# A change to a kernel

A Trainium2 kernel in Tile. Each change is traced through the code before it is run; then its result is given, and at the end why.

## The inputs

From the reference program:

~~~python
D_MODEL = 1024
BATCH = 1
SEQ = 512
DEPTH = 2
N_MIXERS = 2
N_LAYERS_A = (DEPTH + 1) // 2
N_LAYERS_B = DEPTH // 2
MLA_HEADS = 8
QK_NOPE = 128
QK_ROPE = 64
V_DIM = 128
Q_LORA = 384
KV_LORA = 256
ROPE_THETA = 10000.0
SWA_HEADS = 16
SWA_KV_HEADS = 4
SWA_HEAD_DIM = 64
WINDOW = 128
D_FF = 4 * D_MODEL
BLOCK_Q = 128
EPS = 1e-6
DEPTH_2 = 1
HEAD_DIM = 64
HEADS_PER_GROUP = 4
DILATED_GROUPS = ((128, 1), (512, 4), (2048, 16))
N_GROUPS = len(DILATED_GROUPS)
N_ATTN_HEADS = N_GROUPS * HEADS_PER_GROUP
ATTN_WIDTH = N_ATTN_HEADS * HEAD_DIM
ATTN_OUT_WIDTH = HEADS_PER_GROUP * HEAD_DIM
ROT_DIM = HEAD_DIM // 4
ROPE_THETA_2 = 500000.0
BLOCK = 128
POOL_WINDOWS = (2, 4, 8, 16)
POOL_GROUP_WIDTH = 128
POOL_WIDTH = len(POOL_WINDOWS) * POOL_GROUP_WIDTH
N_BRANCHES = 2
IN_WIDTH = 3 * ATTN_WIDTH + POOL_WIDTH + N_BRANCHES * D_MODEL
D_FF_2 = 2816
RMS_EPS = 1e-6
_drawn_inputs = setup_inputs
def setup_inputs(seed=0):
    out = dict(first_inputs(seed))
    for name, value in second_inputs(seed + 1).items():
        if name != "x":
            out[name + "_2"] = value
    return out
def setup_inputs(seed=0):
    import zlib
    import numpy as np
    out = dict(_drawn_inputs(seed))
    spreads = {}
    factors = {'g_mix': 5.706,
     'mla_g_q': 8.0,
     'mla_g_kv': 8.0,
     'swa_b_qkv': 8.0,
     'swa_sinks': 15.22,
     'swa_b_o': 8.0,
     'ffn1_norm_2': 6.457,
     'mix_norm_2': 6.213,
     'pool_scale_2': 18.306,
     'ffn2_norm_2': 25.495,
     'final_norm_2': 7.423}
    for name, (base, spread) in spreads.items():
        noise = np.random.default_rng([zlib.crc32(name.encode()), seed]).standard_normal(out[name].shape)
        drawn = base * np.exp(spread * noise) if base else spread * noise
        out[name] = __import__('jax').numpy.asarray(drawn.astype(out[name].dtype))
    for name, factor in factors.items():
        out[name] = (out[name] * factor).astype(out[name].dtype)
    return out
~~~

## The kernel

This version passes the check below. Parts that the changes do not touch are left out, as marked.

~~~python
from contextlib import ExitStack
import numpy as np
import concourse.bass as bass
import concourse.tile as tile
from concourse import mybir
from concourse._compat import with_exitstack
F32 = mybir.dt.float32
F32R = mybir.dt.float32r
I32 = mybir.dt.int32
AF = mybir.ActivationFunctionType
ALU = mybir.AluOpType
PSUM = bass.MemoryType.PSUM
T = 512
D = 1024
ND = D // 128
NB = T // 128
EPS = 1e-6
FULL = slice(0, T)
HALVES = (slice(0, T // 2), slice(T // 2, T))
# ... lines 20 to 22 left out
MLA_SCALE = 192.0 ** -0.5
POOL_WINDOWS = (2, 4, 8, 16)
RESIDUES = (1, 4, 4)
FF1_GROUPS = (8, 8, 8, 4, 4)
FF2_GROUPS = (6, 6, 6, 4)
_COLS = [
    ("b_ada", 96), ("g_mix", 16), ("g_mlp", 16), ("g_q", 3), ("g_kv", 2),
# ... lines 30 to 33 left out
_n = 0
for _name, _w in _COLS:
    _AT[_name] = (_n, _n + _w)
    _n += _w
NCOLS = _n
def _natural(t, r):
    return t if r == 1 else t.rearrange("p (l r) -> p l r", r=r)
def _strided(t, r):
    return t if r == 1 else t.rearrange("p (r l) -> p l r", r=r)
def _tokens(t, b, r):
    if r == 1:
        return t[:, b * 128:b * 128 + 128]
    return t.rearrange("p (l r) -> p r l", r=r)[:, b]
class _Kernel:
    def __init__(self, ctx, tc, a, out, probe=None):
        self.nc, self.tc, self.a, self.out = tc.nc, tc, a, out
        self.sb = ctx.enter_context(tc.tile_pool(name="sb", bufs=1))
# ... lines 51 to 57 stand in the diff
        self.gains = {}
        self.weight_low = tc.nc.gpsimd
        self.bg = []
        self.jobs = []
    def tile(self, tag, shape=(128, T), dtype=F32, bufs=None):
        self.n += 1
        return self.sb.tile(list(shape), dtype, name=f"{tag}_{self.n}", tag=tag, bufs=bufs or self.bufs.get(tag, 1))
    def const(self, name, shape, dtype=F32):
        return self.sb.tile(list(shape), dtype, name=name, tag=name, bufs=1)
    def psum(self, tag, shape=(128, T)):
        self.n += 1
        return self.ps.tile(list(shape), F32, name=f"{tag}_{self.n}", tag=tag, bufs=2)
    def col(self, name, i=0, n=1):
        lo = _AT[name][0] + i
        return self.cols[:, lo:lo + n]
    def high(self, h, v, scale=None):
        if scale is None:
            self.nc.scalar.copy(h, v)
# ... lines 76 to 82 stand in the diff
    def pair(self, tag, shape=(128, T)):
        return self.tile(tag, shape, F32R), self.tile(tag, shape, F32R)
    def fpair(self, i):
        return self.pair("HA" if i < 5 else "HB")
    def mpair(self, i):
        return self.pair(("M1", "M1", "M1", "M1", "M2", "M2", "M2", "M2", "M3", "M3", "M3", "M4", "M4", "M4")[i % 14])
    def load(self, src, k, c):
        w = self.tile("raw", (128, 1024))[:, :k * c]
        self.nc.sync.dma_start(w if len(src.shape) == 2 else w.rearrange("p (k c) -> p k c", c=c), src)
        return w.rearrange("p (k c) -> p k c", c=c)
    def wsplit(self, w, shape):
        k, c = shape
        h, l = (self.tile(tag, (128, 1024), F32R)[:, :k * c].rearrange("p (k c) -> p k c", c=c) for tag in ("wh", "wl"))
        self.high(h, w)
        self.weight_low.tensor_tensor(out=l, in0=w, in1=h.bitcast(F32), op=ALU.subtract)
        return h, l
    def weight(self, src, k, c=128):
        return self.wsplit(self.load(src, k, c), (k, c))
    def mm(self, out, lhsT, rhs, start, stop):
        self.nc.tensor.matmul(out, lhsT, rhs, start=start, stop=stop, skip_group_check=True)
    def mm3(self, out, wpair, xpair, start, stop):
        (wh, wl), (xh, xl) = wpair, xpair
        self.mm(out, wh, xh, start, False)
        self.mm(out, wh, xl, False, False)
        self.mm(out, wl, xh, False, stop)
    def product(self, out, w, xs, sl=FULL):
        n = len(xs)
        for k, (xh, xl) in enumerate(xs):
            self.mm3(out[:, sl], (w[0][:, k], w[1][:, k]), (xh[:, sl], xl[:, sl]), k == 0, k == n - 1)
    def products(self, todo, xs, halves):
        ws = [(self.weight(*src), self.psum(tag)) for src, tag in todo]
        for sl in HALVES if halves else (FULL,):
            for w, ps in ws:
                self.product(ps, w, xs, sl)
        return [ps for _, ps in ws]
    def push(self, job, first=False):
        self.jobs.insert(0 if first else len(self.jobs), job)
        return job
    def feed(self, n):
        while n and self.jobs:
            if next(self.jobs[0], None) is None:
                self.jobs.pop(0)
            else:
                n -= 1
    def until(self, job):
        while job in self.jobs:
            self.feed(1)
    def product_job(self, src, xs, done, tag="mm"):
        w = self.weight(src, len(xs))
        ps = self.psum(tag)
        for k, x in enumerate(xs):
# ... lines 134 to 136 left out
            yield True
    def partial_job(self, src, xs, js, update, tag="mm"):
        n = len(xs)
        for j in js:
            h, l = self.weight(src[j], n, 1024 // n)
            for c in range(8 // n):
                ps = self.psum(tag)
                cs = slice(c * 128, c * 128 + 128)
                for k, x in enumerate(xs):
                    self.mm3(ps, (h[:, k, cs], l[:, k, cs]), x, k == 0, k == n - 1)
                    if k == n - 1:
                        update(j * (8 // n) + c, ps, FULL)
                    yield True
    def rsqrt(self, v, n):
        nc = self.nc
        y = self.tile("nr_y", (128, 8), bufs=2)[:, :n]
        t = self.tile("nr_t", (128, 8))[:, :n]
        nc.vector.tensor_scalar(out=t.bitcast(I32), in0=v.bitcast(I32), scalar1=1, scalar2=None, op0=ALU.logical_shift_right)
        nc.vector.tensor_scalar(out=y.bitcast(I32), in0=t.bitcast(I32), scalar1=-1, scalar2=0x5F3759DF, op0=ALU.mult, op1=ALU.add)
        for _ in range(3):
            nc.vector.scalar_tensor_tensor(out=t, in0=y, scalar=-0.5, in1=y, op0=ALU.mult, op1=ALU.mult)
            nc.vector.tensor_tensor(out=t, in0=t, in1=v, op=ALU.mult)
            self.newton = nc.vector.scalar_tensor_tensor(out=y, in0=t, scalar=1.5, in1=y, op0=ALU.add, op1=ALU.mult)
        return y
    def square_sum(self, xs, sl=FULL, scale=None, tag="t1"):
        nc = self.nc
        w = sl.stop - sl.start
        s = self.tile(tag)[:, :w]
        for i, x in enumerate(xs):
            q = s if i == 0 else self.tile("t0")[:, :w]
            nc.scalar.activation(q, x[:, sl], AF.Square, scale=1.0 if scale is None else scale[:, i:i + 1])
            if i:
                nc.vector.tensor_tensor(out=s, in0=s, in1=q, op=ALU.add)
        return s
    def columns(self, s):
        ps = self.psum("aux")
        nb = s.shape[1] // 128
        for b in range(nb):
            self.mm(ps[:, b:b + 1], s[:, b * 128:b * 128 + 128], self.ones, True, True)
        return ps[:, :nb]
    def rms(self, sums, n):
        w = sums.shape[1]
        v = self.tile("nr_v", (128, 8))[:, :w]
        self.nc.vector.tensor_scalar(out=v, in0=sums, scalar1=1.0 / n, scalar2=EPS, op0=ALU.mult, op1=ALU.add)
        return self.rsqrt(v, w)
    def norm(self, xs, n, sl=FULL):
        return self.rms(self.columns(self.square_sum(xs, sl)), n)
    def spread(self, r, nb, rows=128):
        ps = self.psum("aux")
# ... lines 186 to 201 stand in the diff
        b = self.col("b_ada", layer * 48 + j)
        start = b
        at = 0
        for w in ws[:len(ws) - shared]:
            n = w.shape[1]
            nc.vector.tensor_tensor_reduce(
                out=w, in0=w, in1=self.cond[:, at:at + n], scale=1.0, scalar=start, op0=ALU.mult, op1=ALU.add, accum_out=m
            )
            start = m
            at += n
        if shared:
            w = ws[-1]
            part = self.tile("part", (128, 1), bufs=4)
            nc.gpsimd.tensor_tensor(out=w, in0=w, in1=self.cond[:, at:], op=ALU.mult)
            nc.scalar.activation(w, w, AF.Copy, accum_out=part)
            nc.vector.tensor_tensor(out=m, in0=start, in1=part, op=ALU.add)
# ... lines 218 to 226 stand in the diff
        return self.mod[layer][:, j:j + 1]
    def modulated(self, i, layer, which, rsb, out, sl=FULL):
        nc = self.nc
        key = layer, which, i
        if key not in self.gains:
            g = self.tile("G", (128, 1), bufs=10)
            gname = "g_mix" if which == 1 else "g_mlp"
            nc.vector.scalar_tensor_tensor(
                out=g, in0=self.mods(layer, f"sc{which}", i), scalar=1.0, in1=self.col(gname, layer * 8 + i),
                op0=ALU.add, op1=ALU.mult,
            )
            self.gains[key] = g
        sh = self.mods(layer, f"sh{which}", i)
        t = self.tile("t2")[:, :sl.stop - sl.start]
        nc.vector.scalar_tensor_tensor(out=t, in0=self.x[i][:, sl], scalar=self.gains[key], in1=rsb, op0=ALU.mult, op1=ALU.mult)
        h, l = out[0][:, sl], out[1][:, sl]
        nc.scalar.activation(h, t, AF.Identity, bias=sh)
        nc.vector.scalar_tensor_tensor(out=l, in0=t, scalar=sh, in1=h.bitcast(F32), op0=ALU.add, op1=ALU.subtract)
    def gained(self, i, gain, out, sl=FULL):
        h, l, x = out[0][:, sl], out[1][:, sl], self.x[i][:, sl]
        self.high(h, x, scale=gain)
        self.nc.vector.scalar_tensor_tensor(out=l, in0=x, scalar=gain, in1=h.bitcast(F32), op0=ALU.mult, op1=ALU.subtract)
    def mod_norm(self, layer, which):
        hs = []
        def step(sl):
            if not hs:
                hs.extend(self.fpair(i) for i in range(ND))
            rsb = self.spread(self.norm(self.x, D, sl), 2)
            for i in range(ND):
                self.modulated(i, layer, which, rsb, hs[i], sl)
        return hs, step
    def setup(self):
        nc, a = self.nc, self.a
        self.cols = self.const("cols", (128, NCOLS))
        nc.sync.dma_start(self.cols, a["cols"])
        self.cond = self.tile("cond", (128, D))
        nc.sync.dma_start(self.cond, a["c"].partition_broadcast(128))
        self.mod = [self.const(f"mod{l}", (128, 48)) for l in range(2)]
        self.x = []
        for i in range(ND):
            x = self.tile("x")
            nc.sync.dma_start(x, a["xT"][i])
            self.x.append(x)
        nc.scalar.activation(self.cond, self.cond, AF.Silu)
        self.ones = self.const("ones", (128, 1))
        nc.vector.memset(self.ones, 1.0)
        self.ones_r = self.const("ones_r", (128, 1), F32R)
        nc.scalar.copy(self.ones_r, self.ones)
        self.ada_ws = []
        self.bg = [(0, j + i) for i in range(8) for j in (8, 0)]
# ... lines 277 to 279 left out
        self.pos = self.tile("M3", (128, T // 2), I32)
# ... lines 281 to 283 left out
    def rope_tables(self):
        nc = self.nc
        g = nc.vector
        ang, k, t = (self.tile("M3", (128, T // 2)) for _ in range(3))
# ... lines 288 to 296 left out
        for c in (c1, c2, c3):
            g.tensor_scalar(out=t, in0=k, scalar1=magic, scalar2=-c, op0=ALU.subtract, op1=ALU.mult)
            g.tensor_tensor(out=r, in0=r, in1=t, op=ALU.add)
        pi = float(np.nextafter(np.float32(np.pi), np.float32(0)))
        def wrap(v, sign):
            g.tensor_scalar(out=t, in0=v, scalar1=sign * pi, scalar2=-sign * two_pi, op0=ALU.is_gt if sign > 0 else ALU.is_lt, op1=ALU.mult)
            g.tensor_tensor(out=v, in0=v, in1=t, op=ALU.add)
# ... lines 304 to 306 left out
        g.tensor_scalar(out=q, in0=r, scalar1=float(np.pi / 2), scalar2=None, op0=ALU.add)
# ... lines 308 to 310 left out
        self.cos, self.sin = self.tile("tab"), self.tile("tab")
        for out, v, scale in ((self.sin, r, self.col("sin_sign")[0:64]), (self.cos, q, 1.0)):
            for h, sl in enumerate(HALVES):
                rows = slice(h * 64, h * 64 + 64)
                for lo in (0, 64):
                    to = slice(lo, lo + 64)
                    nc.scalar.activation(out[to, sl], v[rows], AF.Sin, scale=scale)
    def rotate(self, out, v, cos, sin, engine=None):
        nc = self.nc
        engine = engine or nc.vector
        sw = self.tile("t1")
        for lo, hi in ((0, 32), (32, 0), (64, 96), (96, 64)):
            nc.scalar.copy(sw[lo:lo + 32], v[hi:hi + 32])
        engine.tensor_tensor(out=out, in0=v, in1=cos, op=ALU.mult)
        engine.tensor_tensor(out=sw, in0=sw, in1=sin, op=ALU.mult)
        engine.tensor_tensor(out=out, in0=out, in1=sw, op=ALU.add)
    def stacked(self, v):
        t0, t1 = self.pair("qs")
        for t, own, other in ((t0, slice(0, 64), slice(64, 128)), (t1, slice(64, 128), slice(0, 64))):
            self.high(t[own], v[own])
            self.low(t[other], v[own], t[own])
        return t0, t1
    def heads(self, v, tag, r=1):
        h, l = self.pair(tag)
        s = _natural(v, r)
        self.high(_strided(h, r), s)
        self.low(_strided(l, r), s, _strided(h, r))
        return h, l
    def scores(self, out, q, k, e, qs, ks):
        rows = slice(e * 64, e * 64 + 64)
        (qh, ql), (kh, kl) = q, k
        self.mm(out, qh[rows, qs], kh[rows, ks], True, False)
        self.mm(out, qh[rows, qs], kl[rows, ks], False, False)
        self.mm(out, ql[rows, qs], kh[rows, ks], False, True)
    def mla(self):
        nc, a = self.nc, self.a
# ... lines 347 to 353 stand in the diff
            self.ada_sum(*self.ada_ws[1])
        for i in range(ND):
            wh, wl = self.weight(a["mla_in"][i], 1, 768)
            if i < ND - 1:
                self.ada_ahead(2)
                with self.tc.issue_after(newton.ins):
                    for e, w in enumerate(self.ada_ws[-2:]):
                        self.ada_sum(*w, e)
            xp = self.fpair(i)
            self.modulated(i, 0, 1, rsb, xp)
# ... lines 364 to 434 stand in the diff
                    wh, wl = (w[:, k, 256:512] for w in ws[p, 1])
                    self.mm(ps[:, b % 2], ch[:, tok], wh, k == 0, False)
                    self.mm(ps[:, b % 2], ch[:, tok], wl, False, False)
                    self.mm(ps[:, b % 2], cl[:, tok], wh, False, k == 1)
                vs[p].append((vh[:, b % 2], vl[:, b % 2]))
# ... lines 440 to 506 stand in the diff
    def mla_scores(self, qn, qr, kn, krp, scales, e, out):
        nc = self.nc
        nm = self.tile("nm", (128, NB), bufs=4)
        rw = self.tile("rw", (128, NB), bufs=4)
        t = [self.tile(tag) for tag in (("M2", "M2", "M4") if e else ("P", "P", "P"))]
        ps_ = [t[0][:, :128], t[1], t[0][:, 128:], t[2]]
        out.append((ps_, rw))
        for i in range(NB):
            n = (i + 1) * 128
            qs = slice(i * 128, i * 128 + 128)
            ps = self.psum("s")
            self.mm(ps[:, :n], qn[0][:, qs], kn[0][:, :n], True, False)
            self.mm(ps[:, :n], qn[0][:, qs], kn[1][:, :n], False, False)
            self.mm(ps[:, :n], qn[1][:, qs], kn[0][:, :n], False, False)
            self.mm(ps[:, :n], qr[:, qs], krp[0][:, :n], False, False)
            self.mm(ps[:, :n], qr[:, qs], krp[1][:, :n], False, True)
            s, m = self.tile("t1"), nm[:, i:i + 1]
            nc.vector.tensor_tensor_reduce(
                out=s[:, :n], in0=ps[:, :n], in1=self.mask[:, 384 - i * 128:512], scale=scales[:, i:i + 1],
                scalar=3e38, op0=ALU.add, op1=ALU.min, accum_out=m,
            )
            nc.scalar.activation(ps_[i][:, :n], s[:, :n], AF.Exp, scale=-1.0, bias=m, accum_out=rw[:, i:i + 1])
            yield
    def mla_turned(self, ps_, parts_tag, out):
        nc = self.nc
        parts = [
            (self.tile(parts_tag or "ph", (128, n), F32R), self.tile(parts_tag or "pl", (128, n), F32R))
            for n in (512, 512, 256)
        ]
        out.append(parts)
# ... lines 537 to 540 left out
        ):
            pt = self.psum("aux", (128, 4, 128))
            for at, (i, j) in enumerate(blocks):
# ... lines 544 to 546 left out
            for m, at, n in to:
                self.split(parts[m][0][:, at:at + n], parts[m][1][:, at:at + n], pt[:, lo:lo + n])
                lo += n
            yield
    def mla_values(self, parts, rw, v):
        nc = self.nc
        nc.vector.reciprocal(rw, rw)
        rb = self.tile("t2")
        nc.scalar.copy(rb, self.spread(rw, NB))
        ops = self.psum("acc")
        for j in range(NB):
            n = T - j * 128
            at = (0, 0, 0, 384)[j]
            ph, pl = parts[(0, 1, 2, 1)[j]]
# ... lines 561 to 565 left out
    def partial(self, src, xs, js, update):
        n = len(xs)
        for j in js:
            h, l = self.weight(src[j], n, 1024 // n)
            for c in range(8 // n):
                ps = self.psum("acc")
                cs = slice(c * 128, c * 128 + 128)
                self.product(ps, (h[:, :, cs], l[:, :, cs]), xs)
                update(j * (8 // n) + c, ps, FULL)
    def tail(self, src, xs, update, after):
        self.weight_low = self.nc.vector
        ws = []
# ... lines 578 to 585 left out
                    h, l = self.tile("ph", (128, 4, 128), F32R), self.tile("pl", (128, 4, 128), F32R)
# ... lines 587 to 594 left out
    def add(self, n, y, sl, gate):
        x = self.x[n][:, sl]
        self.nc.vector.scalar_tensor_tensor(out=x, in0=y, scalar=gate, in1=x, op0=ALU.mult, op1=ALU.add)
    def mlp(self, layer, hs, after):
        nc, a = self.nc, self.a
        self.weight_low = nc.vector
        mids = []
        def mid(ps):
            r = self.tile("t0")
# ... lines 604 to 607 left out
        def gated(n, ps, sl):
            self.add(n, ps[:, sl], sl, self.mods(layer, "gt2", n))
        k = 0
        for g, n in enumerate(FF1_GROUPS):
            src = [(a["ff1"][layer * 32 + k + j], ND) for j in range(n)]
            if g == 0:
                for ps in self.products(list(zip(src[:3], ("mm", "mm", "s"))), hs, True):
                    mid(ps)
                src = src[3:]
# ... lines 617 to 619 left out
            last = g == len(FF1_GROUPS) - 1
            xs, src = mids[k:k + n], a[f"ff2_{layer}_{g}"]
# ... lines 622 to 633 left out
    def swa(self, hs):
        nc, a = self.nc, self.a
        self.weight_low = nc.gpsimd
# ... lines 637 to 648 left out
        def gated(n, ps, sl):
            self.add(n, ps[:, sl], sl, self.mods(1, "gt1", n))
        ks = [biased(first[c], self.col("b_k", c), "M3") for c in range(2)]
        v = []
        for _ in self.value_job(hs, a["swa_v"], 1, None, rows[:, 0:256], "M4", v):
# ... lines 654 to 666 left out
            bias = self.tile("tab", (128, 256))
# ... lines 668 to 676 left out
        with self.tc.manual_schedule(engines={mybir.EngineType.PE}):
            job = query(1)
            head = scores(0, 0)
            self.feed(2)
            for n in range(16):
                c, e = n // 2, n % 2
                p, rw = head
                pts = self.band_turned(p)
                self.feed(1)
                if n < 15:
                    if e:
                        self.until(job)
                        if c < 6:
                            job = query(c + 2)
# ... lines 691 to 693 left out
                    of = self.tile("rb")
                r = self.tile("t2")[0:64]
# ... lines 696 to 704 left out
        hs, after = self.mod_norm(1, 2)
        self.tail(a["swa_o"][6:8], o[6:], gated, after)
        return hs
    def value_job(self, hs, src, res, rs, bias, tag, v, ptag="mm"):
        nc = self.nc
        ws = [self.weight(src[i], 4, 256) for i in range(2)]
        ps = [self.psum(ptag, (128, 2, 256)) for _ in range(2)]
# ... lines 712 to 729 left out
    def band_scores(self, q, k, e, bias, scale, first, stats, tag, width=256):
        nc = self.nc
        nm, rw = stats
        tiles = [
            (self.psum("s", (128, 2, width)), self.tile(tag, (128, 2, width)), self.tile("t1", (128, 2, width))) for _ in range(2)
        ]
        for i in (0, 2, 1, 3):
# ... lines 737 to 744 left out
            with self.tc.high_priority(20):
# ... lines 746 to 749 left out
                nc.scalar.activation(
                    p[:, i % 2, width - n:], s[:, i % 2, width - n:], AF.Exp, scale=-1.0, bias=nm[:, i:i + 1],
                    accum_out=rw[:, i:i + 1],
                )
        return [tiles[i // 2][1][:, i % 2] for i in range(NB)]
    def weighted(self, out, v, j, kv, p, start, stop):
        cs = slice(kv * 64, kv * 64 + 64)
# ... lines 757 to 759 left out
    def band_turned(self, ps_):
        nc = self.nc
        pts = []
        for jj in range(2):
            pt = self.psum("aux", (128, 2, 256))
            ph, pl = self.tile("ph", (128, 2, 256), F32R), self.tile("pl", (128, 2, 256), F32R)
# ... lines 766 to 784 left out
    def block_turned(self, ps_):
# ... lines 786 to 788 left out
        ph, pl = self.tile("ph", (128, NB, 128), F32R), self.tile("pl", (128, NB, 128), F32R)
# ... lines 790 to 796 left out
    def ffn_first(self):
# ... lines 798 to 801 left out
        hs, rb = [], []
        def step(sl):
            if not hs:
                hs.extend(self.fpair(i) for i in range(ND))
                rb.append(self.tile("rb"))
# ... lines 807 to 822 left out
    def gained_norm(self, gname, columns=None):
        hs, rb = [], []
        def step(sl):
            if not hs:
                hs.extend(self.fpair(i) for i in range(ND))
                rb.append(self.tile("rb"))
# ... lines 829 to 835 left out
    def ffn(self, hs, rb, which, after):
        nc, a = self.nc, self.a
        self.weight_low = nc.vector
        rb = rb[0]
# ... lines 840 to 843 left out
        for g, n in enumerate(FF2_GROUPS):
            for j in range(k, k + n):
                src = [(a[f"{which}_w1"][j], ND), (a[f"{which}_w3"][j], ND)]
# ... lines 847 to 853 left out
                t, u = self.tile("t0"), self.tile("t1")
# ... lines 855 to 860 left out
            last = g == len(FF2_GROUPS) - 1
            xs, src = mids[k:k + n], a[f"{which}_w2_{g}"]
# ... lines 863 to 871 left out
    def mix_norm(self):
        nc = self.nc
        r = self.const("r_mix", (128, 8))
        hs, rb, norm = self.gained_norm("mix_norm", r)
        def step(sl):
            norm(sl)
            if sl.stop == T:
                ps = self.psum("aux")[:, :NB]
                for b in range(NB):
                    self.mm(ps[:, b:b + 1], _tokens(rb[0][0:1], b, 4), self.ones[0:1], True, True)
                nc.vector.tensor_copy(r[:, NB:], ps)
        return hs, r, rb, step
    def mixer(self, hs, r, rb):
        nc, a = self.nc, self.a
        rb = rb[0]
        self.weight_low = nc.vector
        first = self.products([((a[f"mix_{n}"][c], ND), t) for n, c, t in (("k", 0, "mm"), ("k", 1, "mm"), ("q", 0, "s"))], hs, True)
        cos, sin = self.tile("tab"), self.tile("tab")
        for t, src in ((cos, a["cos2"]), (sin, a["sin2"])):
            nc.sync.dma_start(t, src)
            nc.vector.tensor_tensor(out=t, in0=t, in1=rb, op=ALU.mult)
# ... lines 893 to 897 left out
        ks, vs, qs, jobs = {}, {g: [] for g in range(3)}, {}, {}
        tags = ("M1", "M2", "M1")
        stats = [[self.tile(f"st{g}{w}", (128, NB, 4)) for w in "ml"] for g in range(3)]
        def turned(ps, tag, g):
            t = self.tile("t0")
            self.rotate(t, ps, cos, sin)
            return self.heads(t, tag, RESIDUES[g])
        def keys(g, c):
            def done(ps):
                ks[g, c] = turned(ps, tags[g], g)
            jobs["k", g, c] = self.push(self.product_job((a["mix_k"][2 * g + c], ND)[0], hs, done))
        def values(g, ptag="mm"):
            at = 0 if RESIDUES[g] == 1 else 4
            job = self.value_job(hs, a["mix_v"][2 * g:2 * g + 2], RESIDUES[g], lambda b: r[:, at + b:at + b + 1], None, tags[g], vs[g], ptag)
            jobs["v", g] = self.push(job)
        def query(g, c):
            def done(ps):
                qs[g, c] = turned(ps, "qs", g)
            jobs["q", g, c] = self.push(self.product_job(a["mix_q"][2 * g + c], hs, done))
        def need(*job):
            if job in jobs:
                self.until(jobs[job])
        def scores(n):
            g, c, e = n // 4, n // 2 % 2, n % 2
            need("k", g, c)
            need("q", g, c)
            st = [s[:, :, 2 * c + e] for s in stats[g]]
            bias = masks[:, 0:256] if g == 0 else masks[:, 128 + 128 * g:256 + 128 * g]
# ... lines 926 to 932 stand in the diff
        with self.tc.manual_schedule(engines={mybir.EngineType.PE}):
            values(0, "acc")
            ks[0, 0] = turned(first[0], "M1", 0)
            qs[0, 0] = turned(first[2], "qs", 0)
            ks[0, 1] = turned(first[1], "M1", 0)
# ... lines 938 to 944 stand in the diff
            values(1)
            query(1, 1)
            need("v", 0)
            self.feed(4)
            head = scores(0)
            self.feed(2)
            for n in range(12):
                g, c, e = n // 4, n // 2 % 2, n % 2
                pts = self.block_turned(head) if g else self.band_turned(head)
                self.feed(2)
                if n < 11:
                    head = scores(n + 1)
                need("v", g)
                ops = self.block_values(pts, vs[g], 2 * c + e) if g else self.band_values(pts, vs[g], 2 * c + e)
                if e == 0:
                    og.append(self.tile("M3"))
                res = RESIDUES[g]
# ... lines 962 to 968 stand in the diff
                    query(2, 1)
                if n == 7:
                    self.pools(hs, rb, yp, lambda: gate(3, "M2"))
                    for i in range(4, 9):
                        gate(i, "M2")
                self.feed(12)
            o = self.combine(og, stats)
            for i in range(9, 2 * ND):
                gate(i, "M3" if i < 15 else "M1")
            self.feed(1000)
        merged = []
        def plain(n, ps, sl):
            x = self.x[n][:, sl]
            nc.vector.tensor_tensor(out=x, in0=x, in1=ps[:, sl], op=ALU.add)
        yp = [yp[g] for g in range(4)]
        for n in range(ND):
            w = self.weight(a["branches"][n], 6)
            s = gates[2 * n:2 * n + 2]
            for c, (lo, hi, xs) in enumerate(((0, 2, o), (2, 6, yp))):
                ps = self.psum("s")
                self.product(ps, (w[0][:, lo:hi], w[1][:, lo:hi]), xs)
                nc.scalar.activation(s[c], s[c], AF.Sigmoid)
                nc.vector.tensor_tensor(out=s[c], in0=s[c], in1=ps, op=ALU.mult)
            nc.vector.tensor_tensor(out=s[0], in0=s[0], in1=s[1], op=ALU.add)
            h, l = self.fpair(n)
            self.split(h, l, s[0])
            merged.append((h, l))
            if n >= 4:
                self.partial(a["mix_out"][0:4], merged[:4], [n - 4], plain)
        hs, rb, after = self.gained_norm("ffn2_norm")
        self.tail(a["mix_out"][4:8], merged[4:], plain, after)
        return hs, rb
    def combine(self, og, stats):
        nc = self.nc
        sel = self.tile("tv", (4, 2, 128), F32R)
        t = self.tile("t0", (4, 2, 128))
        nc.sync.dma_start(t, self.a["sel"])
        nc.scalar.copy(sel, t)
        rows = []
        for g, res in enumerate(RESIDUES):
            self.feed(1)
            pair = []
            for st in stats[g]:
                ps = self.psum("aux")
                for b in range(NB):
                    nc.tensor.transpose(ps[:4, b * 128:b * 128 + 128], st[:, b], self.ident)
                w = self.tile("M1")[0:4]
                nc.vector.tensor_copy(_natural(w, res), _strided(ps[:4], res))
                pair.append(w)
            rows.append(pair)
        mn, z = self.tile("M1")[0:4], self.tile("M1")[0:4]
# ... lines 1020 to 1030 left out
        parts = []
# ... lines 1032 to 1034 left out
            h, l = self.tile("ph", (4, T), F32R), self.tile("pl", (4, T), F32R)
# ... lines 1036 to 1038 left out
        for c in range(2):
            acc = None
# ... lines 1041 to 1053 left out
    def pools(self, hs, rb, out, last):
        nc, a = self.nc, self.a
        parts = {}
        def means(g, ps):
            win = POOL_WINDOWS[g]
            p = self.tile("t0")
# ... lines 1060 to 1066 left out
            d = self.tile("P")
# ... lines 1068 to 1072 left out
            parts[g] = self.tile("ph", (128, T), F32R), self.tile("pl", (128, T), F32R)
# ... lines 1074 to 1087 left out
        ps = self.psum("mm")
# ... lines 1089 to 1091 left out
    def finish(self, sl):
        nc = self.nc
        r = self.spread(self.norm(self.x, D, sl), 2)
        for i in range(0, ND, 2):
            y = self.tile("M1", (128, 2, T // 2))
            for c in range(2):
                nc.vector.scalar_tensor_tensor(
                    out=y[:, c], in0=self.x[i + c][:, sl], scalar=self.col("final_norm", i + c), in1=r, op0=ALU.mult, op1=ALU.mult
                )
            nc.sync.dma_start(self.out[i:i + 2, :, sl].rearrange("c p t -> p c t"), y)
    def run(self):
# ... lines 1103 to 1105 left out
        hs1, after = self.mod_norm(1, 1)
# ... lines 1107 to 1110 left out
        hs1, rb, after = self.ffn_first()
        self.mlp(1, hs, after)
        hs, r, rb2, after = self.mix_norm()
# ... lines 1114 to 1128 left out
def _lay(x, c, positions, w_ada, b_ada, g_mix, g_mlp, mla_w_dq, mla_g_q, mla_w_uq, mla_w_dkv,
# ... lines 1130 to 1140 left out
    heads = np.arange(16).reshape(2, 2, 4).transpose(0, 2, 1).reshape(16)
# ... lines 1142 to 1200 left out
    same = (i % 4 == j % 4) & (j <= i)
# ... lines 1202 to 1204 left out
    cos, sin = np.ones((2, 64, T), f), np.zeros((2, 64, T), f)
# ... lines 1206 to 1228 left out
~~~

## The check

Each version is built for the chip and then run in the instruction-level simulator with its race detector on. The run must end, and the outputs must be finite and agree with the reference within bounds. A version can fail by a data race, a semaphore race, a deadlock, NaN or inf, wrong values, a read of memory that it has not written, or a refusal by the build. The simulator fills memory that was never written with NaN and refuses most reads of bytes that still belong to an earlier tile. Tile gives a tile its slot at its first write; tiles of one tag take their slots in the order in which the code first writes them, while other ready work may be reordered; a deadlock over slots is found when the kernel is built. The race detector takes semaphore waits and drains, with what follows from them, as order. Queue order serves between TensorE's matmuls and transposes, except in the row-tile case below; on another engine it does not order a compute instruction's write after an earlier compute instruction's read, whatever the distance. It also counts as data races, when nothing orders them, two engines on one PSUM bank and 32-partition quadrant, reads included; two matmuls from different row tiles of one tiling mode into one bank and quadrant; and two Pool instructions in which different Q7 cores both read or both write the same 16 partitions, the cores being counted from each operand's start partition. A wait on an engine's compute instruction covers its earlier compute instructions. Most reads of SBUF or PSUM bytes last written under another tensor's name are refused, padding included.

## Change 1, to the kernel above

~~~diff
--- before.py
+++ after.py
@@ -51,7 +51,7 @@
         self.ps = ctx.enter_context(tc.tile_pool(name="ps", bufs=1, space=PSUM))
         self.probe = probe or (lambda name, tiles: None)
         self.bufs = {
-            "x": 8, "HA": 10, "HB": 6, "M1": 8, "M2": 8, "M3": 6, "M4": 6, "raw": 4, "ada": 2, "wh": 3, "wl": 3,
+            "x": 8, "HA": 10, "HB": 6, "M1": 8, "M2": 8, "M3": 6, "M4": 6, "raw": 3, "ada": 2, "wh": 3, "wl": 3,
             "t0": 2, "t1": 2, "t2": 2, "P": 3, "ph": 3, "pl": 3, "qs": 4, "tab": 2, "rb": 2,
         }
         self.n = 0
@@ -76,7 +76,7 @@
         else:
             self.nc.scalar.activation(h, v, AF.Copy, scale=scale)
     def low(self, l, v, h):
-        self.nc.vector.tensor_tensor(out=l, in0=v, in1=h.bitcast(F32), op=ALU.subtract)
+        return self.nc.vector.tensor_tensor(out=l, in0=v, in1=h.bitcast(F32), op=ALU.subtract)
     def split(self, h, l, v):
         self.high(h, v)
         self.low(l, v, h)
@@ -186,16 +186,23 @@
         for b in range(nb):
             self.nc.tensor.transpose(ps[:rows, b * 128:(b + 1) * 128], r[:, b:b + 1].to_broadcast([128, rows]), self.ident)
         return ps[:rows, :nb * 128]
-    def ada_load(self, layer, j, tags=None):
+    def ada_load(self, layer, j, tags=("raw",)):
         src = self.a["w_ada"][layer * 48 + j]
-        if tags is None:
-            w = self.tile("raw", (128, D))
-            self.nc.sync.dma_start(w, src)
-            return layer, j, [w]
-        ws = [self.tile(tag) for tag in tags]
+        n = D // len(tags)
+        ws = [self.tile(tag, (128, n)) for tag in tags]
         for k, w in enumerate(ws):
-            self.nc.sync.dma_start(w, src[:, k * T:k * T + T])
+            self.nc.sync.dma_start(w, src[:, k * n:k * n + n])
         return layer, j, ws
+    def ada_start(self, layer, j, ws):
+        w, = ws
+        self.nc.gpsimd.tensor_tensor(out=w, in0=w, in1=self.cond, op=ALU.mult)
+        return layer, j, w
+    def ada_finish(self, layer, j, w):
+        part = self.tile("part", (128, 1), bufs=4)
+        self.nc.scalar.activation(w, w, AF.Copy, accum_out=part)
+        self.nc.vector.tensor_tensor(
+            out=self.mod[layer][:, j:j + 1], in0=part, in1=self.col("b_ada", layer * 48 + j), op=ALU.add
+        )
     def ada_sum(self, layer, j, ws, shared=0):
         nc = self.nc
         m = self.mod[layer][:, j:j + 1]
@@ -218,9 +225,9 @@
     def ada_ahead(self, n):
         for _ in range(n):
             self.ada_ws.append(self.ada_load(*self.bg.pop(0), ("M1", "M1") if len(self.bg) % 2 else ("M2", "M2")))
-    def step_ada(self, n=1, shared=0):
+    def step_ada(self, n=1):
         for _ in range(min(n, len(self.bg))):
-            self.ada_sum(*self.ada_load(*self.bg.pop(0)), shared)
+            self.ada_sum(*self.ada_load(*self.bg.pop(0)))
     def mods(self, layer, what, i):
         j = i + 8 * ("sh1", "sc1", "gt1", "sh2", "sc2", "gt2").index(what)
         assert (layer, j) not in self.bg
@@ -347,7 +354,7 @@
         r = self.norm(self.x, D)
         rsb = self.tile("P")
         nc.scalar.copy(rsb, self.spread(r, NB))
-        outs = [self.psum(t) for t in ("mm", "mm", "s", "s", "acc", "acc")]
+        outs = [self.psum(t) for t in ("mm", "s", "s", "acc", "acc", "mm")]
         newton = self.newton
         self.ada_sum(*self.ada_ws[0])
         with self.tc.issue_after(newton.ins):
@@ -364,71 +371,40 @@
             if i == 6:
                 with self.tc.issue_after(newton.ins):
                     self.rope_tables()
-            for n in range(6):
+            for n in (5, 0, 1, 2, 3, 4):
                 s = slice(n * 128, n * 128 + 128)
                 product = self.mm3(outs[n], (wh[:, 0, s], wl[:, 0, s]), xp, i == 0, i == ND - 1)
         nc.sync.dma_start(self.mask, a["mask_mla"])
+        ws, qr, vs, parts = {}, {}, {}, {}
         self.weight_low = nc.vector
         self.bg = [(0, 16 + i) for i in range(8)] + [(0, j + i) for i in range(8) for j in (32, 24)] + [(0, 40 + i) for i in range(8)]
         self.bg += [(1, j) for j in range(48)]
-        def squares(ps, tag):
-            s = self.tile(tag)
-            for i, p in enumerate(ps):
-                q = s if i == 0 else self.tile("t0")
-                nc.scalar.activation(q, p, AF.Square)
-                if i:
-                    nc.vector.tensor_tensor(out=s, in0=s, in1=q, op=ALU.add)
-            return s
-        cq = []
-        for i, p in enumerate(outs[0:3]):
-            h, l = self.pair("HA")
-            g = self.col("g_q", i)
-            self.high(h, p, scale=g)
-            last = nc.vector.scalar_tensor_tensor(out=l, in0=p, scalar=g, in1=h.bitcast(F32), op0=ALU.mult, op1=ALU.subtract)
-            cq.append((h, l))
-        q_rs = self.const("q_rs", (128, NB))
-        q_sum = squares(outs[0:3], "rb")
-        kr = self.tile("t2")
-        nc.scalar.copy(kr, outs[5])
-        self.rotate(kr, kr, self.cos, self.sin, nc.gpsimd)
-        krp = self.pair("M3")
-        self.split(*krp, kr)
-        ckv = []
-        def latents(last):
-            kv_rb = self.tile("rb")
-            with self.tc.issue_after(last.ins):
-                s = self.rms(self.columns(squares(outs[3:5], "t1")), 256)
-            nc.scalar.copy(kv_rb, self.spread(s, NB))
-            for i, p in enumerate(outs[3:5]):
-                t = self.tile("t0")
-                nc.vector.scalar_tensor_tensor(out=t, in0=p, scalar=self.col("g_kv", i), in1=kv_rb, op0=ALU.mult, op1=ALU.mult)
-                ckv.append(self.pair("HA"))
-                self.split(*ckv[-1], t)
-        self.probe("cq", [cq[i][0] for i in range(3)])
-        def split(ps, tag):
-            h, l = self.pair(tag)
-            self.split(h, l, ps)
-            return h, l
+        def fetch(i, p):
+            if (p, i) not in ws:
+                ws[p, i] = self.weight(*((a["mla_uqn"][p], 3, 256), (a["mla_ukv"][p], 2, 512), (a["mla_uqr"][p], 3))[i])
+            return ws[p, i]
         def gated(n, ps, sl):
             self.add(n, ps[:, sl], sl, self.mods(0, "gt1", n))
-        o = []
-        ws, qr, vs, parts = {}, {}, {}, {}
+        cq, ckv, o, heads, pts, started, late = [], [], [], [], [], [], []
         def turned(p):
-            w = self.weight(a["mla_uqr"][p], 3)
+            w = fetch(2, p)
             ps = self.psum("mm")
             for k in range(3):
                 self.mm3(ps, (w[0][:, k], w[1][:, k]), cq[k], k == 0, k == 2)
-                if k == 2:
-                    t = self.tile("t0")
-                    nc.scalar.copy(t, ps)
-                    self.rotate(t, t, self.cos, self.sin, nc.gpsimd)
-                    qr[p] = self.stacked(t)
-                yield True
+                if k < 2:
+                    yield True
+            t = self.tile("t0")
+            nc.scalar.copy(t, ps)
+            def finish():
+                self.rotate(t, t, self.cos, self.sin)
+                qr[p] = self.stacked(t)
+            late.append(finish)
+            yield True
         def values(p):
             vs[p] = []
             for b in range(NB):
                 if b % 2 == 0:
-                    ps = self.psum("mm", (128, 2, 256))
+                    ps = self.psum("acc", (128, 2, 256))
                     vh, vl = self.pair("M4" if p % 2 else "M3", (128, 2, 256))
                 tok = slice(b * 128, b * 128 + 128)
                 for k, (ch, cl) in enumerate(ckv):
@@ -440,67 +416,144 @@
                 if b % 2:
                     self.split(vh, vl, ps)
                 yield True
-        def part(n, i, xs):
-            p, e = n // 2, n % 2
-            if e == 0:
-                ws[p, i] = self.weight(a["mla_ukv"][p], 2, 512) if i else self.weight(a["mla_uqn"][p], 3, 256)
-            h, l = ws[p, i]
-            cs = slice(e * 128, e * 128 + 128)
+        def part(n, i):
+            if n > 7:
+                return
+            xs = (cq, ckv)[i]
+            h, l = fetch(i, n // 2)
+            cs = slice(n % 2 * 128, n % 2 * 128 + 128)
             ps = self.psum("mm")
             for k, x in enumerate(xs):
                 self.mm3(ps, (h[:, k, cs], l[:, k, cs]), x, k == 0, k == len(xs) - 1)
-                if k == len(xs) - 1:
-                    parts[n, i] = split(ps, "HB")
-                yield True
+            parts[n, i] = self.pair("HB" if n else "M1")
+            self.split(*parts[n, i], ps)
         def scores(n):
             return self.mla_scores(parts.pop((n, 0)), qr[n // 2][n % 2], parts.pop((n, 1)), krp, q_rs, n % 2, heads)
-        def keys_and_queries(n, i):
-            if n < 8:
-                for _ in part(n, i, (cq, ckv)[i]):
-                    pass
-        heads, pts = [], []
-        with self.tc.manual_schedule(engines={mybir.EngineType.PE}):
-            self.push(turned(0))
-            self.feed(3)
-            keys_and_queries(0, 0)
-            latents(last)
-            keys_and_queries(1, 0)
-            self.push(turned(1))
-            self.feed(3)
-            with self.tc.issue_after(self.newton.ins):
-                s = self.rms(self.columns(q_sum), 384)
-                nc.vector.tensor_scalar(out=q_rs, in0=s, scalar1=-MLA_SCALE, scalar2=None, op0=ALU.mult)
-            keys_and_queries(0, 1)
-            self.push(values(0))
-            self.feed(4)
+        def ada_point():
+            if len(started) == 2 or not self.bg[0] < (0, 40):
+                self.ada_finish(*started.pop(0))
+            if self.bg[0] < (0, 40):
+                started.append(self.ada_start(*self.ada_load(*self.bg.pop(0), ("ada",))))
+        def output(p):
+            src = a["mla_o"][2 * p:2 * p + 2]
+            pieces = [self.weight(src[0], 2, 512)]
+            xs = o[2 * p:2 * p + 2]
+            def job():
+                for j in range(2):
+                    h, l = pieces[j]
+                    for c in range(4):
+                        ps = self.psum("acc")
+                        cs = slice(c * 128, c * 128 + 128)
+                        for k, x in enumerate(xs):
+                            self.mm3(ps, (h[:, k, cs], l[:, k, cs]), x, k == 0, k == 1)
+                            if k:
+                                gated(j * 4 + c, ps, FULL)
+                            yield True
+            return job(), lambda: pieces.append(self.weight(src[1], 2, 512))
+        def steps(job, n):
+            for _ in range(n):
+                next(job)
+        def finish_late():
+            while late:
+                late.pop(0)()
+        engines = {mybir.EngineType.PE, mybir.EngineType.DVE, mybir.EngineType.Activation}
+        with self.tc.manual_schedule(engines=engines):
+            self.weight_low = nc.gpsimd
+            fetch(2, 0)
+            fetch(0, 0)
+            kr = self.tile("t2")
+            nc.scalar.copy(kr, outs[5])
+            for i, p in enumerate(outs[0:3]):
+                h, l = self.pair("HA")
+                g = self.col("g_q", i)
+                self.high(h, p, scale=g)
+                nc.vector.scalar_tensor_tensor(out=l, in0=p, scalar=g, in1=h.bitcast(F32), op0=ALU.mult, op1=ALU.subtract)
+                cq.append((h, l))
+            q_sq = [self.tile("ph") for _ in range(3)]
+            nc.scalar.activation(q_sq[0], outs[0], AF.Square)
+            kv_sum = self.square_sum(outs[3:5])
+            fetch(2, 1)
+            steps(turned(0), 3)
+            part(0, 0)
+            r = self.rms(self.columns(kv_sum), 256)
+            self.rotate(kr, kr, self.cos, self.sin, nc.gpsimd)
+            fetch(1, 0)
+            steps(turned(1), 3)
+            kv_rb = self.tile("rb")
+            nc.scalar.copy(kv_rb, self.spread(r, NB))
+            ts = []
+            for i, p in enumerate(outs[3:5]):
+                ts.append(self.tile("P"))
+                nc.vector.scalar_tensor_tensor(out=ts[i], in0=p, scalar=self.col("g_kv", i), in1=kv_rb, op0=ALU.mult, op1=ALU.mult)
+                ckv.append(self.pair("HA"))
+                self.high(ckv[i][0], ts[i])
+            for t, (h, l) in zip(ts, ckv):
+                self.low(l, t, h)
+            part(1, 0)
+            for s, p in zip(q_sq[1:], outs[1:3]):
+                nc.scalar.activation(s, p, AF.Square)
+                nc.gpsimd.tensor_tensor(out=q_sq[0], in0=q_sq[0], in1=s, op=ALU.add)
+            part(0, 1)
+            steps(values(0), 4)
+            late.pop(0)()
+            s = self.columns(q_sq[0])
+            part(1, 1)
+            q_rs = self.const("q_rs", (128, NB))
+            nc.vector.tensor_scalar(out=q_rs, in0=self.rms(s, 384), scalar1=-MLA_SCALE, scalar2=None, op0=ALU.mult)
+            krp = self.pair("M3")
+            self.split(*krp, kr)
+            fetch(0, 1)
+            fetch(1, 1)
             for _ in scores(0):
-                self.feed(1)
-            keys_and_queries(1, 1)
+                pass
             for n in range(8):
                 p, e = n // 2, n % 2
-                self.step_ada(3, 1)
+                if n == 2:
+                    out, piece = output(0)
+                if n == 4:
+                    out, piece = output(1)
                 nxt = scores(n + 1) if n < 7 else iter(())
                 turn = self.mla_turned(heads[n][0], "M2" if e else None, pts)
                 next(nxt, None)
                 next(nxt, None)
                 next(turn)
-                if e == 0 and 0 < p < 3:
-                    self.push(turned(p + 1))
+                ada_point()
                 next(nxt, None)
                 next(turn)
-                keys_and_queries(n + 2, 0)
+                part(n + 2, 0)
+                if n in (3, 5):
+                    piece()
+                if n == 1:
+                    fetch(0, 2)
+                finish_late()
                 next(nxt, None)
                 next(turn)
-                keys_and_queries(n + 2, 1)
+                part(n + 2, 1)
+                if n == 0:
+                    fetch(2, 2)
+                if n == 3:
+                    fetch(2, 3)
+                ada_point()
+                if n == 1:
+                    fetch(1, 2)
+                    steps(turned(2), 3)
                 if e == 0 and p < 3:
-                    self.push(values(p + 1))
-                if e and p in (1, 2):
-                    self.push(self.partial_job(a["mla_o"][2 * p - 2:2 * p], o[2 * p - 2:2 * p], range(2), gated, "acc"))
-                if e == 0 or p == 0:
-                    self.feed(2)
+                    steps(values(p + 1), 4)
+                steps(out, {3: 4, 5: 4, 6: 6}.get(n, 0)) if n > 2 else None
                 cs = slice(e * 128, e * 128 + 128)
                 o.append(self.mla_values(pts[n], heads[n][1], [(vh[:, cs], vl[:, cs]) for vh, vl in vs[p]]))
-                self.feed(1000)
+                ada_point()
+                if n == 3:
+                    steps(out, 4)
+                    fetch(0, 3)
+                    steps(turned(3), 3)
+                    steps(out, 8)
+                    fetch(1, 3)
+                if n == 5:
+                    steps(out, 6)
+            while started:
+                self.ada_finish(*started.pop(0))
+        self.weight_low = nc.vector
         hs, after = self.mod_norm(0, 2)
         self.tail(a["mla_o"][4:8], o[-4:], gated, after)
         return hs
@@ -926,7 +979,7 @@
             return self.band_scores(qs[g, c], ks[g, c], e, bias, 0.125, 3e38, st, "P", 128 if g else 256)
         def gate(i, tag):
             def done(ps):
-                t = self.tile(tag)
+                t = self.tile(tag) if isinstance(tag, str) else tag
                 nc.vector.tensor_tensor(out=t, in0=ps, in1=rb, op=ALU.mult)
                 gates.append(t)
             self.push(self.product_job(a["gates"][i], hs, done))
@@ -938,7 +991,8 @@
             self.feed(12)
             query(0, 1)
             keys(1, 0)
-            gate(0, "ada")
+            pair = self.tile("ada", (128, 2, T))
+            gate(0, pair[:, 0])
             keys(1, 1)
             query(1, 0)
             gate(1, "cond")
@@ -962,7 +1016,7 @@
                 nc.scalar.copy(_natural(og[-1][e * 64:e * 64 + 64], res), _strided(ops, res))
                 if n == 3:
                     keys(2, 0)
-                    gate(2, "ada")
+                    gate(2, pair[:, 1])
                     keys(2, 1)
                     query(2, 0)
                     values(2)
~~~

### Trace

1. Hunks in order.
 - `bufs`: `raw` goes from 4 to 3.
 - `low` returns its instruction.
 - `ada_load` takes a tag tuple, with width `D // len(tags)`. `ada_start` (Pool multiply) and `ada_finish` (ACT accumulate, DVE add) are new.
 - `step_ada` loses `shared`.
 - `outs` tags become mm, s, s, acc, acc, mm, and the first loop runs n = 5, 0..4.
 - The MLA body is rewritten with PE, DVE and ACT all under `manual_schedule`. It touches HA, HB, M1, M3, P, ph, t0, t1, t2, rb, qs, wh/wl, ada and all four PSUM tags.
 - Mixer: gates 0 and 2 share one `ada` tile of (128, 2, T).

2. Space. `raw` loses one 4096-byte slot per partition. `ada` has 2 slots, which held 2048 bytes in the visible uses and now hold 4096, since `n = D // 1 = 1024` floats: at most +4096. The net is 0. `q_sq` reuses `ph` (512 floats) and `part` already existed with 4 slots. Space closes.

3. PSUM at entry. Does `outs` still fit two banks a tag? mm holds outs[0] and [5], s holds [1] and [2], acc holds [3] and [4], leaving aux for `spread`. `turned(0)` needs an mm bank. outs[5] is last read by `nc.scalar.copy(kr, outs[5])`; outs[0] by `high`, the DVE subtract and `Square` into q_sq[0]; all are written earlier. `values(0)` needs acc: outs[3] and [4] are last read by the `ts` products, earlier. `scores(0)` needs s: outs[1] and [2] are last read by the Square loop, earlier. No wait points forward.

4. With three engines in program order, a slot wait on a later release can be a deadlock.
 - Start: (2,0) and (0,0), then (2,1) after the last `mla_in` weight, whose matmuls are earlier. `turned(0)` frees (2,0); (1,0) takes it. `turned(1)` frees (2,1), `part(1,0)` frees (0,0), and `values(0)` with `part(1,1)` frees (1,0). Then (0,1) and (1,1): two live.
 - n=0: (2,2) makes three. n=1: `part(3,0)` frees (0,1) before `fetch(0, 2)`; `part(3,1)` frees (1,1) (values(1) ran at n=0) before `fetch(1, 2)`; `turned(2)` frees (2,2).
 - n=2: `output(0)` loads its first piece: three live. n=3: `part(5,0)` frees (0,2), then `piece()`; `part(5,1)` frees (1,2), then `fetch(2, 3)`. 4+4 steps use up piece 0, then `fetch(0, 3)`; `turned(3)` frees (2,3); 8 steps free piece 1; `fetch(1, 3)`.
 - n=4: `output(1)` makes three. n=5: `part(7,0)` frees (0,3) before `piece()`.
 The maximum is three and every release comes before the next request. Each `raw` tile is freed by its own `high` and `low`, so three suffice here.

5. Generator counts. `turned` yields at k=0, k=1 and after the copy: 3, matching `steps(..., 3)`. `values` yields 4. `output` yields 2*4*2 = 16; output(0) gets 4+4+8 at n=3, output(1) gets 4+6 at n=5 and 6 at n=6. `pieces[1]` is first indexed at step 9, after `piece()` in both cases. No StopIteration.

6. Is `qr` present when `scores` takes it? `late` holds finishes 0 and 1; `late.pop(0)()` sets qr[0] before scores(0). `finish_late` at n=0 sets qr[1], needed by scores(2) at n=1. turned(2) is finished at n=2 for scores(4) at n=3; turned(3) at n=4 for scores(6) at n=5. `qs` has 4 slots: qr[2] takes those of qr[0], last read by scores(1) at n=0; qr[3] those of qr[1], last read by scores(3) at n=2.

7. t0 has 2 slots and the deferred finishes hold it. `square_sum` uses one before turned(0), and its DVE add is earlier. Copies 0 and 1 then hold both until the pop, and the code between (`part`, `rms`, `values`, P-tagged `ts`) has no t0. Later one copy at most is pending when `mla_values` runs, leaving one slot. t1: kv_sum ends at `columns`, the kr `sw` is on Pool, and the next `sw` takes the freed slot. kr holds one t2 until the krp split, before any `rb`.

8. Larger tags. HA: 6 for cq plus 4 for ckv is 10. HB: parts (1,0), (1,1), (2,0) make 6; (2,1) is written after the fourth `next(nxt)`, when scores(1) has read its pairs. M3: values(0) takes 4 and krp 2, and values(2) reuses the first 4. M4: 4 values plus one score tile. P: ts takes two beside `rsb`, which the loop has finished with. ph: three `q_sq`, freed by the Pool adds and `columns` before `mla_turned`. M2: two score tiles plus six parts is 8.

9. The tag of the `o` tiles is in left-out lines. If M1, with 8 slots, the first four pairs fill it; o[4] and o[5] need o[0] and o[1], freed by output(0) at the end of n=3. o[6] needs o[2], freed by the last six steps of output(1), placed before `mla_values` at n=6. M1 pairs of part(0,*) end with scores(0). Even in that tight case it holds.

10. Ada pipeline. Three points for each of eight n give 24, and `bg` has 8+16 = 24 entries below (0,40). Points 1 and 2 only start; points 3..24 finish one and start one; the final loop finishes two. `pop(0)` never meets an empty list. First `gated`: n=3 before the third point, after 11 points and 9 finishes, so all gt1 columns 16..23 are written. mod_norm(0,2) needs 24..39, all finished by the closing loop. The two `ada` slots: the third load follows the ACT pass of the first. `ada_start` is Pool on SBUF only, with partitions 0..127 in and out, so each core stays on its own partitions. The sum plus `b_ada` equals what the old `ada_sum` with `shared` 1 gave.

11. Is q still right? cq carries only `g_q`; `q_sq[0]` collects three squares by ACT and Pool, `columns` sums them, and q_rs is `-MLA_SCALE` times the root. It is written before scores(0). ckv is scaled by kv_rb before its split. kr is rotated in place on Pool after the ACT copies into `sw`, with Tile's tracking supplying the waits. The DVE inputs in `stacked` have equal start partitions, 0 or 64.

12. Operands. Pool never receives PSUM: rotate on kr (SBUF), q_sq, weight lows and ada are all SBUF, consistent with the Trainium skill's "PSUM — Partial Sum Buffer" rule that GpSimd cannot touch it. PSUM is read by at most one operand of each DVE instruction. Bank sharing between engines is serialized by Tile, since each PSUM tile has its own bank.

13. Mixer. `pair[:, 0]` and `pair[:, 1]` are written by separate gates before their Sigmoids; both halves belong to one tile that lives until the merge. Gate order 0, 1, 2 is unchanged. `isinstance(tag, str)` keeps the other calls. Nothing is read unwritten.

14. Residue: other callers of `step_ada` and the inside of `tail` with three `raw` slots are in left-out lines and decide nothing visible. The riskiest new access is the third wh/wl slot at n=3, closed by `steps(out, 4)` completing piece 0 before `fetch(0, 3)`. The forecast is that the version passes, with a slot deadlock as the remaining danger.

Verdict before the run: it passes the check (chance of passing: 77 in 100).

### Result

The version passed the check.

## Why change 1 passed

A near version deadlocked:

~~~text
DeadlockException: Deadlock detected!
Tile ada_266_1046 (needed by I-1047, InstDMACopy from kernel.py::194) is waiting for a slot of tag 'ada' of pool 'sb' (bufs=2); all of that tag's slots are held by ada_234_893, ada_253_980.
Tile tab_1204_5844 (needed by I-5845, InstDMACopy from kernel.py::721) is waiting for a slot of tag 'tab' of pool 'sb' (bufs=2); all of that tag's slots are held by tab_122_494, tab_123_495.
Tile raw_291_1125 (needed by I-1126, InstDMACopy from kernel.py::91) is waiting for a slot of tag 'raw' of pool 'sb' (bufs=3); all of that tag's slots are held by raw_199_803, raw_202_809, raw_250_974.
[cut]
~~~

From that version to this one:

~~~diff
--- before.py
+++ after.py
@@ -426,5 +426,5 @@
             for k, x in enumerate(xs):
                 self.mm3(ps, (h[:, k, cs], l[:, k, cs]), x, k == 0, k == len(xs) - 1)
-            parts[n, i] = self.pair("HB")
+            parts[n, i] = self.pair("HB" if n else "M1")
             self.split(*parts[n, i], ps)
         def scores(n):
~~~

The easiest place to break is the four operand pairs built before `scores(0)`. The code writes `part(0, 0)`, `part(1, 0)`, `part(0, 1)`, `part(1, 1)`, each a pair of two tiles, and `"HB": 6` gives six slots. With `self.pair("HB")` the first three pairs fill the tag. The fourth then waits for a release that only the score matmuls of `scores(0)` or `scores(1)` can give, and these are written later. PE, DVE and ACT all stand under `manual_schedule`, each in its own order: the split of `krp`, which the score matmuls also read, is written later on ACT and DVE and cannot move ahead of the fourth pair's writes.

`self.pair("HB" if n else "M1")` puts head 0's four tiles in `M1` (8 slots). `HB` then holds (1,0), (1,1) and (2,0), six tiles; (2,1) comes after the fourth `next(nxt)`, when `scores(1)` has read its pairs.

The near version's printed message names `ada`, `tab` and `raw`; no `HB` line is printed and the rest is cut. These are likely knock-on waits: `raw_199_803` and `raw_202_809` fit `fetch(0, 1)` and `fetch(1, 1)`, whose `high` sits on ACT behind the stuck pair. The single differing line pins the cause. The rule of slots comes from the code and the message; the near version was stopped while it was being built, so it never ran.

On a chip. No chip run of this version is shown, and a pass in the simulator leaves that open.

The trace in hindsight. The forecast was right. Step 8 decided it: "parts (1,0), (1,1), (2,0) make 6" recounts to three pairs in six slots, and step 9 adds that "M1 pairs of part(0,*) end with scores(0)". The trace did not weigh what four pairs in `HB` would do, and step 14 ranked the `wh`/`wl` slot at n=3 as riskiest; the near version shows the operand pairs were as tight. Step 9 rested on left-out lines for the tag of the `o` tiles, and step 14 left `tail` and other callers of `step_ada` open; the pass settles these for the simulator. The counts of 24 ada points, 9 finishes before the first `gated`, and 16 output steps recount correctly.

To carry over. When several engines are put under a manual schedule, count for each tag the tiles written before the first reader that frees one, and compare with the slots, pairs counting two. Where a deadlock message lists other tags, look for the earliest unfillable request in code order.
